# A change to a kernel

A Trainium2 kernel in raw Bass. Each change is traced through the code before it is run; then its result is given, and at the end why.

## The inputs

From the reference program:

~~~python
D_MODEL = 1024
BATCH = 1
SEQ = 2048
DEPTH = 2
A_EXPAND = 2
A_WIDTH = A_EXPAND * D_MODEL
A_GROUPS = 8
A_GROUP_DIM = A_WIDTH // A_GROUPS
CHUNK = 128
HEAD_DIM = 64
Q_HEADS = D_MODEL // HEAD_DIM
KV_HEADS = 2
Q_PER_KV = Q_HEADS // KV_HEADS
WINDOW = 128
ROPE_THETA = 10000.0
EPS = 1e-6
kernel_name = "yoco_gmlp_swa_sink_hybrid"
_drawn_inputs = setup_inputs
def setup_inputs(seed: int = 0) -> dict:
    key = jax.random.key(seed)
    ks = jax.random.split(key, 24)
    na = DEPTH // 2
    nb = DEPTH - na
    D = D_MODEL
    f32 = jnp.float32
    nrm = lambda k, shape, s: jax.random.normal(k, shape, f32) * s
    x = nrm(ks[0], (BATCH, SEQ, D), 1.0)
    c = nrm(ks[1], (BATCH, D), 1.0)
    positions = jnp.broadcast_to(jnp.arange(SEQ, dtype=jnp.int32)[None, :], (BATCH, SEQ))
    return {
        "x": x,
        "c": c,
        "positions": positions,
        "a_norm": 1.0 + nrm(ks[2], (na, D), 0.02),
        "a_ada_w": nrm(ks[3], (na, D, 3 * D), 0.5 * D ** -0.5),
        "a_ada_b": nrm(ks[4], (na, 3 * D), 0.01),
        "a_w_in": nrm(ks[5], (na, D, 3 * A_WIDTH), D ** -0.5),
        "a_ln_g": 1.0 + nrm(ks[6], (na, A_WIDTH), 0.02),
        "a_ln_b": nrm(ks[7], (na, A_WIDTH), 0.02),
        "a_w_s": nrm(ks[8], (na, A_GROUPS, CHUNK, CHUNK), CHUNK ** -0.5),
        "a_b_s": 1.0 + nrm(ks[9], (na, A_GROUPS, CHUNK), 0.02),
        "a_w_out": nrm(ks[10], (na, A_WIDTH, D), A_WIDTH ** -0.5),
        "kv_norm": 1.0 + nrm(ks[11], (D,), 0.02),
        "w_kv": nrm(ks[12], (D, 2 * KV_HEADS * HEAD_DIM), D ** -0.5),
        "b_norm": 1.0 + nrm(ks[13], (nb, D), 0.02),
        "b_ada_w": nrm(ks[14], (nb, D, 3 * D), 0.5 * D ** -0.5),
        "b_ada_b": nrm(ks[15], (nb, 3 * D), 0.01),
        "b_w_in": nrm(ks[16], (nb, D, 2 * Q_HEADS * HEAD_DIM), D ** -0.5),
        "b_sinks": nrm(ks[17], (nb, Q_HEADS), 0.5),
        "b_w_out": nrm(ks[18], (nb, Q_HEADS * HEAD_DIM, D), (Q_HEADS * HEAD_DIM) ** -0.5),
        "final_norm": 1.0 + nrm(ks[19], (D,), 0.02),
    }
def setup_inputs(seed=0):
    import zlib
    import numpy as np
    out = dict(_drawn_inputs(seed))
    spreads = {}
    factors = {'a_norm': 8.0,
     'a_ada_b': 8.0,
     'a_ln_g': 25.585,
     'a_ln_b': 24.779,
     'a_b_s': 8.0,
     'kv_norm': 25.763,
     'b_norm': 25.378,
     'b_ada_b': 8.0,
     'b_sinks': 64.0,
     'final_norm': 7.924}
    for name, (base, spread) in spreads.items():
        noise = np.random.default_rng([zlib.crc32(name.encode()), seed]).standard_normal(out[name].shape)
        drawn = base * np.exp(spread * noise) if base else spread * noise
        out[name] = __import__('jax').numpy.asarray(drawn.astype(out[name].dtype))
    for name, factor in factors.items():
        out[name] = (out[name] * factor).astype(out[name].dtype)
    return out
~~~

## The kernel

This version passes the check below. Parts that the changes do not touch are left out, as marked.

~~~python
import concourse.bass as bass
from concourse import mybir
from contextlib import ExitStack
F32 = mybir.dt.float32
F32R = mybir.dt.float32r
I32 = mybir.dt.int32
U32 = mybir.dt.uint32
ALU = mybir.AluOpType
ACT = mybir.ActivationFunctionType
AXIS_X = mybir.AxisListType.X
P = 128
D = 1024
SEQ = 2048
WIDTH = 2 * D
KT = D // P
T = 512
NG = SEQ // T
NC = T // P
GROUPS = 8
GD = WIDTH // GROUPS
FT = WIDTH // P
HEAD = 64
HEADS = D // HEAD
KVH = 2
EPS = 1e-6
BIG = -1e30
SCALE = HEAD ** -0.5
THETA = 10000.0
TWO_PI = 6.283185307179586
C1 = 6.28125
C2 = 0.0019350051879882812
C3 = TWO_PI - C1 - C2
MAGIC = 12582912.0
PI_BELOW = 3.1415925
U_V, U_UZ, U_AO, A_UNITS = 0, 8, 24, 32
FIRST_B = A_UNITS * NG
def b_order():
    units = []
    for i in range(NG):
        units.append(("kv", i, 0, 0))
        for n in range(4):
            for ku in range(2):
                units.append(("qz", i, n, ku))
        if i >= 1:
            for n in range(2):
                for ku in range(2):
                    units.append(("b", i - 1, n, ku))
    for ku in range(2):
        for n in range(2):
            units.append(("b", NG - 1, n, ku))
    return units
B_UNITS = b_order()
B_AT = {unit: ub for ub, unit in enumerate(B_UNITS)}
# ... lines 54 to 61 stand in the diff
        for s in range(count):
            slots.append(range(first + n * s // count, first + n * (s + 1) // count))
        first = edge
    return slots
SLOTS = b_slots()
ATT = NG * STEPS
def values_after(slot):
    return min(3, len(slot) - 1)
def unit_of(pc):
    return B_UNITS[pc // 8] + (pc % 8,) if 0 <= pc < B_PIECES else (None, 0, 0, 0, 0)
def by_halves(u):
    if u < FIRST_B:
        return u % 2 == 0 and u % A_UNITS != U_AO + 6
    kind, g, n, ku = B_UNITS[u - FIRST_B]
    return kind == "kv" or ku == 0 or (kind == "b" and n == 1 and g < NG - 1) or (kind == "qz" and n == 3 and g == 0)
def freed(u, hh):
    return 4 + 4 * hh if by_halves(u) else 8
def order(u, k):
    return (k % 4, k // 4) if by_halves(u) else (k // 2, k % 2)
SPLIT_UNITS = [("kv", 0, 0)] + [("qz", n, ku) for n in range(4) for ku in range(2)] \
    + [("b", n, ku) for n in range(2) for ku in range(2)]
SPLITS = 2 * len(SPLIT_UNITS)
SPLIT_STAGES = [(i, q) for i in range(NG) for q in ((1, 2) if i else ()) + (6, 7, 8, 9, 10)]
FIRST_GATED = 2 * SPLIT_UNITS.index(("b", 0, 0))
def split_at(i, q):
    return SPLIT_STAGES.index((i, q)) if (i, q) in SPLIT_STAGES else None
def splits_by(i, m):
    return sum(1 for s, (g, _) in enumerate(SPLIT_STAGES) if g <= i and s % 2 == m)
def split_landed(s):
    return 16 * sum(2 if SPLIT_UNITS[t // 2][0] == "qz" else 1 for t in range(s % 2, s + 1, 2))
def split_of(u, hh):
# ... lines 93 to 99 stand in the diff
        if by_halves(FIRST_B + pc // 8):
            return (kind, g, n, k - 4) if k >= 4 else (None, 0, 0, 0)
        return (kind, g, n, k // 2) if k % 2 == 1 else (None, 0, 0, 0)
    return None, 0, 0, 0
def query_at(pc):
    kind, g, n, j = column_at(pc)
    return (g, 2 * n + j) if kind == "qz" and j < 2 else None
def gate_at(pc):
    kind, g, n, j = column_at(pc)
    return (g, 2 * n + j - 2) if kind == "qz" and j >= 2 else None
def gates_at(pc):
    return [gate_at(last) for last in (pc - 1, pc) if gate_at(last) and (last % 8 == 7) == (last == pc)]
def keys_in(s):
    for g in range(NG):
        ready = 8 * B_AT[("kv", g, 0, 0)] + 9
        if SLOTS[s][values_after(SLOTS[s])] >= ready and (s == 0 or SLOTS[s - 1][values_after(SLOTS[s - 1])] < ready):
            return g
    return None
ROW_C, ROW_AN, ROW_KVN, ROW_BN, ROW_LNG, ROW_LNB, ROW_AB, ROW_BB = 0, 8, 16, 24, 32, 48, 64, 80
ROWS = 96
SMALL = 1536
def step_of(a):
    g, st = a // STEPS, a % STEPS
    hg, blk = st // 4, st % 4
    return g, hg, blk, hg // 2, 4 * hg
def yoco_kernel(nc, x, c, positions, a_norm, a_ada_w, a_ada_b, a_w_in, a_ln_g, a_ln_b, a_w_s, a_b_s,
                a_w_out, kv_norm, w_kv, b_norm, b_ada_w, b_ada_b, b_w_in, b_sinks, b_w_out,
                final_norm, out):
    ctx = ExitStack()
    with ctx:
        base = (nc.sbuf_base + 63) // 64 * 64
        ctx.enter_context(nc.sbuf_tensor("arena", [P, (nc.sbuf_bytes_remaining - 256) // 4], F32))
        limit = nc.sbuf_top
        here = [base]
        K = 1024
        def region(size):
            at = here[0]
            here[0] += size
            return at
        def place(name, at, shape, dt):
            return nc.alloc_sbuf_tensor_at(name, [P] + shape, dt, offset=at)
        raw_at, whi_at = region(16 * K), region(16 * K)
        h_at, y_at, v_at = region(32 * K), region(32 * K), region(32 * K)
        x_at, x1_at, gt, sp_at = region(16 * K), region(16 * K), region(16 * K), region(12 * K)
        ga_at = region(4 * K)
        raw = [place(f"w_raw{p}", raw_at + 8 * K * p, [4, 512], F32) for p in range(2)]
        whi = [place(f"w_hi{p}", whi_at + 8 * K * p, [4, 512], F32R) for p in range(2)]
        wlo = [place(f"w_lo{p}", raw_at + 8 * K * p, [4, 512], F32R) for p in range(2)]
        def as_kv(w):
            return w[:].rearrange("p a (b n) -> p (a b) n", b=2)
        h = place("h", h_at, [KT, 2, T], F32R)
        r = place("r", h_at, [KT, 2, T], F32R)
# ... lines 152 to 161 left out
        zg = place("zg", v_at, [KT, T], F32)
# ... lines 163 to 181 left out
        kw = place("kw", sp_at + 4 * K, [T], F32)
# ... lines 183 to 219 left out
        sc = small("sc", KT)
        sct = small("sct", KT)
        ga, sa, gb, sb_ = small("ga", KT), small("sa", KT), small("gb", KT), small("sb", KT)
# ... lines 223 to 240 left out
        xkd = nc.dram_tensor("kv_input", [NG, KT, P, 2, T], F32).ap()
        hbd = nc.dram_tensor("b_input", [NG, KT, P, 2, T], F32).ap()
        wsd = nc.dram_tensor("b_weights_split", [SPLITS, 2, P, 2, T], F32).ap()
        ozd = nc.dram_tensor("oz_kept", [NG - 1, KT, P, 2, T], F32).ap()
# ... lines 245 to 292 left out
        k_read, k_roped, rope_read, roped, q_lo = sem("k_read", 1), sem("k_roped", 1), sem("rope_read", 8), sem("roped", 8), sem("q_lo", 8)
# ... lines 294 to 318 left out
        def stage_of(i, kt):
            return (0, KT * i + kt) if i < NG - 1 else (kt % 2, (KT * i if kt % 2 == 0 else 0) + kt // 2)
# ... lines 321 to 328 left out
        @block.sync
        def _(sp):
            wa = a_w_in[0].rearrange("(k p) n -> p k n", p=P)
            wo = a_w_out[0].rearrange("(k p) n -> p k n", p=P)
            wkv = w_kv.rearrange("(k p) n -> p k n", p=P)
            wb = b_w_in[0].rearrange("(k p) n -> p k n", p=P)
            wbo = b_w_out[0].rearrange("(k p) n -> p k n", p=P)
            def a_half(u, hh):
                p, n = u % 2, u % A_UNITS
                there = raw[p][:, 2 * hh:2 * hh + 2]
                if n < U_UZ:
                    j, kt = n // 2, 4 * (n % 2) + 2 * hh
                    sp.dma_start(there, wa[:, kt:kt + 2, WIDTH + 512 * j:WIDTH + 512 * j + 512]) \
                        .then_inc(raw_in[2 * p + hh], 16)
                elif n < U_AO:
                    g, kt = (n - U_UZ) // 2, 4 * (n % 2) + 2 * hh
                    sp.dma_start(there[:, :, 0:GD], wa[:, kt:kt + 2, GD * g:GD * g + GD]) \
                        .then_inc(raw_in[2 * p + hh], 16)
                    sp.dma_start(there[:, :, GD:2 * GD], wa[:, kt:kt + 2, 2 * WIDTH + GD * g:2 * WIDTH + GD * g + GD]) \
                        .then_inc(raw_in[2 * p + hh], 16)
                else:
                    k, nn = (n - U_AO) // 2, n % 2
                    sp.dma_start(there, wo[:, 4 * k + 2 * hh:4 * k + 2 * hh + 2, 512 * nn:512 * nn + 512]) \
                        .then_inc(raw_in[2 * p + hh], 16)
            def b_half(u, hh):
                p = u % 2
                for m, w in ((0, whi[p]), (1, wlo[p])):
                    sp.dma_start(w[:, 2 * hh:2 * hh + 2].bitcast(F32), wsd[split_of(u, hh), m]) \
                        .then_inc(raw_in[2 * p + hh], 16)
            def load_split(s):
                m, (kind, n, ku), hh = s % 2, SPLIT_UNITS[s // 2], s % 2
                kt = 4 * ku + 2 * hh
                if s >= 2:
                    sp.wait_ge(split_out[m], 32 * (s // 2))
                if kind == "kv":
                    there, src = wsr[m][:].rearrange("p a (b n) -> p (a b) n", b=2), wkv[:, 4 * hh:4 * hh + 4, :]
                elif kind == "b":
                    there, src = wsr[m][:], wbo[:, kt:kt + 2, 512 * n:512 * n + 512]
                else:
                    there, src = wsr[m][:, :, 0:256], wb[:, kt:kt + 2, 256 * n:256 * n + 256]
                    sp.dma_start(wsr[m][:, :, 256:512], wb[:, kt:kt + 2, D + 256 * n:D + 256 * n + 256]) \
                        .then_inc(split_in[m], 16)
                sp.dma_start(there, src).then_inc(split_in[m], 16)
            def keep_split(s):
                sp.wait_ge(split_lo, s + 1)
                sp.dma_start(wsd[s, 0], wsh[s % 2][:].bitcast(F32)).then_inc(split_out[s % 2], 16)
                sp.dma_start(wsd[s, 1], wsl[s % 2][:].bitcast(F32)).then_inc(split_out[s % 2], 16)
            def a_stage(i, q):
# ... lines 377 to 392 stand in the diff
                        sp.wait_ge(piece_done, pieces(u - 2, freed(u - 2, hh)))
                    if u < FIRST_B:
                        a_half(u, hh)
                    else:
                        b_half(u, hh)
            def load_x(n):
                if n >= 1:
                    sp.wait_ge(xt_full, at("xt_full", n - 1, 8))
                sp.dma_start(xs[:], x[0, T * n:T * n + T, :].rearrange("(c p) d -> p c d", p=P)).then_inc(x_in, 16)
            def ada_piece(piece, kts=range(KT)):
                w = (a_ada_w if piece < 3 else b_ada_w)[0]
                for kt in kts:
                    n = KT * piece + kt
                    if n >= 4:
                        sp.wait_ge(ada_used, n - 3)
                    sp.dma_start(adw[:, n % 4, :], w[P * kt:P * kt + P, D * (piece % 3):D * (piece % 3) + D]) \
                        .then_inc(ada_in[n % 4], 16)
            def keep_turned(i, kt):
                m, _ = stage_of(i, kt)
                sp.wait_ge(turned, at("turned", i, kt + 1))
                sp.dma_start(xkd[i, kt], xks[m][:].bitcast(F32)).then_inc(xk_out[m], 16)
                sp.dma_start(hbd[i, kt], hbs[m][:].bitcast(F32)).then_inc(hb_out[m], 16)
            def load_turned(kept, out_, g, first, n, arrived):
                for m in range(2 if g == NG - 1 else 1):
                    sp.wait_ge(out_[m], 16 * (KT * (g + 1) if g < NG - 1 else (KT * g + 4, 4)[m]))
                sp.dma_start(r[:, first:first + n].bitcast(F32), kept[g, first:first + n].rearrange("k p a t -> p k a t")) \
                    .then_inc(arrived, 16)
            def load_xk(g, part):
                first, n = ((0, 4), (4, 2), (6, 2))[part]
                load_turned(xkd, xk_out, g, first, n, xk_in[part])
            def load_hb(g, part):
                load_turned(hbd, hb_out, g, 2 * part, 2, hb_in[part])
            def swap_halves(n):
                for q in range(4):
                    o = 32 * (q ^ 1)
                    sp.dma_start(zo[n % 2][32 * q:32 * q + 32, :], tt[n % 2][o:o + 32, :]).then_inc(sw_in[n % 2], 16)
            load_rows(sp, ROW_SOURCES[:4], rows_in[0])
            ada_piece(0, range(4))
            load_x(0)
            ada_piece(0, range(4, KT))
            ada_piece(1, range(2))
            unit(0)
            ada_piece(1, range(2, 5))
            unit(1)
            ada_piece(1, range(5, KT))
            for i in range(NG):
                first = A_UNITS * i
                if i >= 1:
# ... lines 441 to 462 left out
                else:
                    for n in range(2, 6):
                        unit(first + U_AO + n)
                    sp.wait_ge(tab_out, 16 * NG)
                sp.dma_start(x1[:], x[0, T * i:T * i + T, :].rearrange("(c p) d -> p c d", p=P)).then_inc(x1_in, 16)
                for n in range(2 if i else 6, 10):
                    unit(first + U_AO + n)
# ... lines 470 to 486 left out
            for s, slot in enumerate(SLOTS):
                a = s - PRO_SLOTS
                g, st = a // STEPS, a % STEPS
                if st == 0 and 0 <= a < ATT and g >= 1:
# ... lines 491 to 500 left out
                for k, pc in enumerate(slot):
# ... lines 502 to 521 left out
                    tile = query_at(pc - 1)
                    if tile is not None:
                        sp.wait_ge(rope_read, at("rope_read", tile[0], tile[1] + 1))
# ... lines 525 to 529 left out
                    keys = keys_in(s)
                    if keys is not None and k == values_after(slot):
# ... lines 532 to 534 left out
                    if kt is not None:
                        keep_turned(NG - 1, kt)
                    cnk = final_chunk(pc - 7)
                    if cnk is not None:
                        keep_y(sp, *cnk)
                    done = a - 3
                    if k == 2 and 0 <= done < ATT - STEPS and done % 4 == 3:
                        for m in range(2):
                            n = 2 * (done // 4) + m
                            sp.wait_ge(oz_lo, n + 1)
                            sp.dma_start(ozd[n // KT, n % KT], ozs[m][:].bitcast(F32)).then_inc(oz_out[m], 16)
            for pc in range(B_PIECES, B_PIECES + 8):
                cnk = final_chunk(pc - 7)
                if cnk is not None:
# ... lines 549 to 551 left out
        def _(pool):
# ... lines 553 to 587 left out
            def split(i, q):
                s = split_at(i, q)
                if s is None:
# ... lines 591 to 656 left out
            def tasks(pc):
                cnk = final_chunk(pc - 2)
                if cnk is not None:
# ... lines 660 to 662 left out
            for s, slot in enumerate(SLOTS):
                a = s - PRO_SLOTS
                if 0 <= a - 1 < ATT:
                    mask(a - 1)
                if 0 <= a < ATT:
                    normalise(a)
                for pc in slot:
                    tasks(pc)
            for pc in range(B_PIECES, B_PIECES + 6):
                tasks(pc)
        @block.scalar
        def _(act):
# ... lines 675 to 677 left out
            s_.activation(sct[:], vec[:, ROW_C:ROW_C + KT], ACT.Tanh, scale=0.5).then_inc(act_pro, 1)
# ... lines 679 to 684 left out
            def split(i, q):
                s = split_at(i, q)
                if s is None:
# ... lines 688 to 710 left out
            def h_round(n, kt):
# ... lines 712 to 715 left out
                elif n >= 2 and kt == 0:
                    act.wait_ge(hb_out[0], 16 * KT * (n - 1))
# ... lines 718 to 720 left out
            def turned_round(i, kt, b):
                m, before = stage_of(i, kt)
                act.wait_ge(t1_full, at("t1_full", i, kt + 1))
                if before:
                    act.wait_ge(xk_out[m], 16 * before)
                    act.wait_ge(hb_out[m], 16 * before)
# ... lines 727 to 739 left out
            for kt in range(KT):
                h_round(0, kt)
            for i in range(NG):
# ... lines 743 to 804 left out
                hi(first + U_AO + 6)
                hi(first + U_AO + 7)
                if i < NG - 1:
                    for kt in range(KT):
                        h_round(i + 1, kt)
                        if kt == 3:
                            hi(first + A_UNITS, (0,))
                        if kt == 5:
                            hi(first + A_UNITS, (1,))
                    hi(first + A_UNITS + 1)
            x1_squares(NG - 1)
            act.wait_ge(y_lo, at("y_lo", NG - 1, 16))
            oz_pairs = [0]
            def oz_round(a):
                g, hg = a // STEPS, a % STEPS // 4
                for m in range(2):
                    n = 2 * hg + m
                    act.wait_ge(o_done, a + 1)
                    if g < NG - 1:
                        if oz_pairs[0]:
                            act.wait_ge(oz_out[m], 16 * oz_pairs[0])
                        else:
                            act.wait_ge((xk_out, hb_out)[m][0], 16 * (KT * (NG - 1) + 4))
                        there = ozs[m]
                    else:
                        there = oz_tile(g, n)
                        if n >= 4:
                            act.wait_ge(piece_done, b_pieces(8 * B_AT[("b", g - 1, 1, 0)] + 8))
                        else:
                            act.wait_ge(s_full, a + 1)
                    s_.activation(there[:, 0, :], zg[:, n, :], ACT.Copy).then_inc(oz_hi, 1)
                if g < NG - 1:
                    oz_pairs[0] += 1
            def tasks(pc):
                kind, g, n, ku, k = unit_of(pc)
                if kind == "kv" and k == 7:
                    if g >= 1:
                        act.wait_ge(vf_shifted, g)
                    for cnk in range(NC):
                        if cnk < 3:
                            act.wait_ge(kv_full, at("kv_full", g, cnk + 1))
                        else:
                            act.wait_ge(piece_done, b_pieces(pc + 1))
                        s_.activation(kvf[:, cnk + 1, :], bank(cnk, 2 * P), ACT.Copy).then_inc(kv_copied, 1)
                tile = gate_at(pc)
                if tile is not None:
                    g1, m = tile
                    act.wait_ge(piece_done, b_pieces(pc + 1))
# ... lines 853 to 859 stand in the diff
                    if g2 >= 1:
                        act.wait_ge(s_full, STEPS * (g2 - 1) + 4 * (m // 2) + 4)
                    whole = wh[(8 * g2 + m) % 3]
                    s_.activation(qs[0:64, 2 * m, :], whole[0:64, :], ACT.Copy, scale=SCALE)
                    s_.activation(qs[64:P, 2 * m + 1, :], whole[64:P, :], ACT.Copy, scale=SCALE).then_inc(q_hi, 1)
                cnk = final_chunk(pc - 1)
                if cnk is not None:
                    act.wait_ge(bo_read, at("bo_read", cnk[0], cnk[1] + 5))
                    squares(xr_of(*cnk), ssq2[:, cnk[1]:cnk[1] + 1]).then_inc(x2_sq, 1)
                kt = turned_at(pc - 1)
                if kt is not None:
                    turned_round(NG - 1, kt, 4 + kt % 4)
            def kv_round(g, kh):
                rows_, cols_ = slice(64 * kh, 64 * kh + 64), slice(P + HEAD * kh, P + HEAD * kh + HEAD)
                act.wait_ge(d_f, at("d_f", g, kh + 1))
                s_.activation(ks[rows_, kh, 0, P:5 * P], kw[rows_, :], ACT.Copy)
                s_.activation(vst[:, 1:5, kh, 0:HEAD], kvf[:, 1:5, cols_], ACT.Copy)
                s_.activation(dst[:, :, kh, 0:HEAD], df[:], ACT.Copy).then_inc(kv_hi_done, 1)
            def kv_double(g, kh):
                here_, there = slice(64 * kh, 64 * kh + 64), slice(64 - 64 * kh, 128 - 64 * kh)
                act.wait_ge(kv_lo_done, at("kv_lo_done", g, kh + 1))
                s_.activation(ks[there, kh, :, P:5 * P], ks[here_, kh, :, P:5 * P].bitcast(F32), ACT.Copy) \
                    .then_inc(k_dup, 1)
            for s, slot in enumerate(SLOTS):
                a = s - PRO_SLOTS
                if 0 <= a - 1 < ATT:
                    act.wait_ge(pt_full, a)
                    if a >= 2:
                        act.wait_ge(pv_full, a - 1)
                    else:
                        act.wait_ge(xk_out[1], 16 * 4)
                        act.wait_ge(hb_out[1], 16 * 4)
                    s_.activation(pt[:, 0, :], bank(6), ACT.Copy).then_inc(pt_hi, 1)
                if 0 <= a < ATT:
                    act.wait_ge(m_ready, a + 1)
                    if a >= 2:
                        act.wait_ge(pt_full, a - 1)
                    for n in range(4):
                        last = s_.activation(pp[:, a % 2, n, :],
                                             ps[:, 2047 + 256 * n + P:2048 + 256 * n + 2 * P],
                                             ACT.Exp, bias=negm[:, a % 2, n:n + 1],
                                             accum_out=psum_[:, a % 2, n:n + 1])
                    last.then_inc(p_exp, 1)
                if 0 <= a < ATT:
                    if a % STEPS == 3:
# ... lines 905 to 911 stand in the diff
                        oz_round(a - 2)
                    if k == values_after(slot) and 0 <= a - 1 < ATT:
                        act.wait_ge(pv_full, a)
                        if a >= 2:
                            act.wait_ge(o_done, a - 1)
# ... lines 917 to 923 stand in the diff
                    kv_double(before, 0)
            for pc in range(B_PIECES, B_PIECES + 6):
                tasks(pc)
        @block.vector
        def _(dve):
            v = nc.vector
            def cols(row, n):
                return vec[:, row:row + n]
            dve.wait_ge(pe_pro, 1)
            v.tensor_copy(vec[:], bank(0, ROWS)).then_inc(dve_pro, 1)
            dve.drain()
            v.tensor_scalar(lngh[:], cols(ROW_LNG, FT), 0.5, None, ALU.mult)
            v.tensor_scalar(lnbh[:], cols(ROW_LNB, FT), 0.5, None, ALU.mult)
            dve.wait_ge(act_pro, 1)
            v.scalar_tensor_tensor(sct[:], sct[:], 1.0, cols(ROW_C, KT), ALU.add, ALU.mult)
            dve.drain()
            v.tensor_scalar(sc[:], sct[:], 0.5, None, ALU.mult)
            def ada_sum(piece):
                for kt in range(KT):
                    n = KT * piece + kt
                    dve.drain()
                    dve.wait_ge(ada_in[n % 4], 16 * (n // 4 + 1))
                    if kt == 0:
                        if piece >= 1:
                            dve.wait_ge(ada_mm, piece)
                        v.tensor_scalar(acc[:], adw[:, n % 4, :], sc[:, 0:1], None, ALU.mult) \
                            .then_inc(ada_used, 1)
                    else:
                        v.scalar_tensor_tensor(acc[:], adw[:, n % 4, :], sc[:, kt:kt + 1], acc[:],
                                               ALU.mult, ALU.add).then_inc(ada_used, 1)
            def ada_columns(b, col, row_bias, row_norm, g_dst, s_dst, signal=None):
                v.tensor_tensor(s_dst, bank(b, KT, col), cols(row_bias, KT), ALU.add)
                v.tensor_tensor(g_dst, bank(b, KT, col + KT), cols(row_bias + KT, KT), ALU.add)
                dve.drain()
                last = v.scalar_tensor_tensor(g_dst, g_dst, 1.0, cols(row_norm, KT), ALU.add, ALU.mult)
                if signal is not None:
                    last.then_inc(signal, 1)
                dve.drain()
            def x_scale(n):
                dve.wait_ge(x_rstd, at("x_rstd", n, 1))
                for cnk in range(NC):
                    last = v.tensor_scalar(xs[:, cnk, :], xs[:, cnk, :], x_rs[:, cnk:cnk + 1], None, ALU.mult)
                last.then_inc(x_norm, 1)
            def x1_scale(n):
                dve.wait_ge(x1_out, at("x1_out", n, 64))
                dve.wait_ge(x1_rstd, at("x1_rstd", n, 1))
                for cnk in range(NC):
                    last = v.tensor_scalar(x1[:, cnk, :], x1[:, cnk, :], r1[:, cnk:cnk + 1], None, ALU.mult)
# ... lines 972 to 981 left out
            for kt in range(KT):
# ... lines 983 to 1017 left out
            def gate_split(i, q):
                s = split_at(i, q)
                if s is None or s < FIRST_GATED:
# ... lines 1021 to 1141 left out
            def rope_end(n, whole, done):
                dve.wait_ge(sw_in[n % 2], 64 * (n // 2 + 1))
                dve.drain()
                v.tensor_tensor(whole[:], whole[:], zo[n % 2][:], ALU.add).then_inc(done, 1)
            def kv_shift(g, kh):
                cols_ = slice(P + HEAD * kh, P + HEAD * kh + HEAD)
                if g == 0:
                    dve.wait_ge(zeroed, 1)
                else:
                    done = STEPS * (g - 1) + 8 * kh + 8
                    dve.wait_ge(s_full, done)
                    dve.wait_ge(pv_full, done)
                    dve.nop(nofuse=True)
                    v.tensor_copy(ks[:, kh, :, 0:P], ks[:, kh, :, 4 * P:5 * P].bitcast(F32))
                    v.tensor_copy(vst[:, 0, kh, :], vst[:, 4, kh, :].bitcast(F32))
                dve.wait_ge(kv_copied, at("kv_copied", g, 4))
                v.tensor_tensor(df[:], kvf[:, 1:5, cols_], kvf[:, 0:4, cols_], ALU.subtract).then_inc(d_f, 1)
            def kv_rest(g, kh):
                rows_, cols_ = slice(64 * kh, 64 * kh + 64), slice(P + HEAD * kh, P + HEAD * kh + HEAD)
                dve.wait_ge(kv_hi_done, at("kv_hi_done", g, kh + 1))
                v.tensor_tensor(ks[rows_, kh, 1, P:5 * P], kw[rows_, :], ks[rows_, kh, 0, P:5 * P].bitcast(F32),
                                ALU.subtract)
                v.tensor_tensor(vst[:, 1:5, kh, HEAD:P], kvf[:, 1:5, cols_], vst[:, 1:5, kh, 0:HEAD].bitcast(F32),
                                ALU.subtract)
                v.tensor_tensor(dst[:, :, kh, HEAD:P], df[:], dst[:, :, kh, 0:HEAD].bitcast(F32), ALU.subtract) \
                    .then_inc(kv_lo_done, 1)
            def oz_rest(a):
                g, hg = a // STEPS, a % STEPS // 4
                for m in range(2):
                    n = 2 * hg + m
                    there = ozs[m] if g < NG - 1 else oz_tile(g, n)
                    dve.wait_ge(oz_hi, at("oz_hi", g, n + 1))
                    v.tensor_tensor(there[:, 1, :], zg[:, n, :], there[:, 0, :].bitcast(F32), ALU.subtract) \
                        .then_inc(oz_lo, 1)
            def tasks(pc):
                kind, g, n, cnk = column_at(pc)
                if kind == "b":
                    dve.wait_ge(piece_done, b_pieces(pc + 1))
                    if n == 0 and cnk == 0:
                        dve.wait_ge(*((xr_in, 16 * (g + 1)) if g < NG - 1 else (xl_in, 32)))
                    b, half = cnk + (4 if g == NG - 1 and n == 1 else 0), slice(512 * n, 512 * n + 512)
                    dve.drain()
                    v.tensor_tensor(xr_of(g, cnk)[:, half], xr_of(g, cnk)[:, half], bank(b), ALU.add) \
                        .then_inc(bo_read, 1)
                kind, g, n, ku, k = unit_of(pc)
                if kind == "kv" and k == 5 and g >= 1:
                    v.tensor_copy(kvf[:, 0, P:2 * P], kvf[:, 4, P:2 * P]).then_inc(vf_shifted, 1)
                for gz, m in gates_at(pc):
                    dve.wait_ge(zb_tanh, at("zb_tanh", gz, m + 1))
                    v.scalar_tensor_tensor(zg[:, m, :], zg[:, m, :], 1.0, bank(2 + m % 2), ALU.add, ALU.mult) \
                        .then_inc(zg_done, 1)
                tile = query_at(pc)
                if tile is not None:
# ... lines 1195 to 1205 stand in the diff
                    dve.drain()
                    dve.wait_ge(q_hi, at("q_hi", g3, m + 1))
                    v.scalar_tensor_tensor(qs[64:P, 2 * m, :], whole[0:64, :], SCALE,
                                           qs[0:64, 2 * m, :].bitcast(F32), ALU.mult, ALU.subtract)
                    v.scalar_tensor_tensor(qs[0:64, 2 * m + 1, :], whole[64:P, :], SCALE,
                                           qs[64:P, 2 * m + 1, :].bitcast(F32), ALU.mult, ALU.subtract) \
                        .then_inc(q_lo, 1)
                if pc == 4:
                    x1_scale(NG - 1)
                kt = turned_at(pc - 2)
                if kt is not None:
                    turned_rest(NG - 1, kt, 4 + kt % 4)
                cnk = final_chunk(pc - 4)
                if cnk is not None:
                    q, k = cnk
                    if q == 0 and k == 0:
                        dve.wait_ge(fn_in, 16)
                    dve.wait_ge(x2_rstd, at("x2_rstd", q, k + 1))
                    v.scalar_tensor_tensor(xr_of(q, k), xr_of(q, k), r2[:, k:k + 1], fn[:],
                                           ALU.mult, ALU.mult).then_inc(final, 1)
            def gated_output(a):
                g, hg, blk, kh, h0 = step_of(a)
                f0 = h0 // 2
                dve.wait_ge(o_low, a + 1)
                high = ps[0:64, 3584:4096].rearrange("p (m e q) -> p m e q", m=2, e=2)
                v.tensor_tensor(obt[0:64], high[:, :, 0, :], ot[0:64], ALU.add)
                v.tensor_tensor(obt[64:P], high[:, :, 1, :], ot[64:P], ALU.add)
                dve.drain()
                gated = zg[:, f0:f0 + 2, P * blk:P * blk + P]
                v.scalar_tensor_tensor(gated, obt[:], 0.5, gated, ALU.mult, ALU.mult).then_inc(o_done, 1)
            for s, slot in enumerate(SLOTS):
                a = s - PRO_SLOTS
                if 0 <= a < ATT:
                    g, hg, blk, kh, h0 = step_of(a)
                    at_ = a % 2
                    both = ps[:, 2048:3072].rearrange("p (h k) -> p h k", h=4)
                    dve.wait_ge(s_full, a + 1)
                    dve.nop(nofuse=True)
                    v.copy_predicated(both[:, :, P:2 * P], prev[:, None, :].bitcast(U32).broadcast_to([P, 4, P]),
                                      both[:, :, 0:P])
                    dve.drain()
                    if g == 0 and blk == 0:
                        v.tensor_tensor(both[:, :, P:2 * P], both[:, :, P:2 * P],
                                        bias0[:, None, :].broadcast_to([P, 4, P]), ALU.add)
                        dve.drain()
                    v.tensor_copy(both[:, :, P - 1:P], sinks[:, h0:h0 + 4, None])
                    dve.drain()
                    v.tensor_reduce(negm[:, at_, :], both[:, :, P - 1:2 * P], AXIS_X, ALU.max, negate=True) \
                        .then_inc(m_ready, 1)
# ... lines 1255 to 1261 stand in the diff
                    if k == 0:
# ... lines 1263 to 1270 stand in the diff
                            elif a % STEPS == 3:
# ... lines 1272 to 1279 stand in the diff
                        dve.nop(nofuse=True)
                        rope_start(6, 9 * now, kw, k_read)
                if before is not None:
                    kv_rest(before, 0)
                if now is not None:
                    kv_shift(now, 0)
            for pc in range(B_PIECES, B_PIECES + 6):
                tasks(pc)
        @block.tensor
        def _(pe):
            t_ = nc.tensor
            def split3(dst_, stat, mov, start, stop):
                t_.matmul(dst_, stat[0], mov[0], start=start, stop=False)
                t_.matmul(dst_, stat[0], mov[1], start=False, stop=False)
                return t_.matmul(dst_, stat[1], mov[0], start=False, stop=stop)
            pe.wait_ge(pool_pro, 1)
            for k in range(2):
                pe.wait_ge(rows_in[k], 16 * 4)
            t_.transpose(bank(0, ROWS), rows[0:ROWS, :], ident[0:ROWS, 0:ROWS]).then_inc(pe_pro, 1)
            def ada_columns(piece, b, col):
                pe.wait_ge(ada_used, KT * (piece + 1))
                for m in range(KT):
                    last = t_.matmul(bank(b, 1, col + m), acc[:, P * m:P * m + P], ones[:, 0:1],
                                     start=True, stop=True)
                last.then_inc(ada_mm, 1)
            def ada_rows(piece, b):
                pe.wait_ge(ada_used, KT * (piece + 1))
                for n in range(2):
                    last = t_.matmul(bank(b + n), ones[:], acc[:, 512 * n:512 * n + 512], start=True, stop=True)
                last.then_inc(ada_mm, 1)
            def x_transposes(n, kt):
                b = kt % 4 if n else 4 + kt % 4
                if kt == 0:
                    pe.wait_ge(x_norm, at("x_norm", n, 1))
                if kt >= 4:
                    pe.wait_ge(h_hi, at("h_hi", n, kt - 3))
                elif n >= 1:
                    pe.wait_ge(ao_read, at("ao_read", n - 1, kt + 1))
                for cnk in range(NC):
                    last = t_.transpose(bank(b, P, P * cnk), xs[:, cnk, P * kt:P * kt + P], ident[:])
                last.then_inc(xt_full, 1)
            def x1_transposes(i, kt, b):
                pe.wait_ge(x1_norm, at("x1_norm", i, 1))
                if i == NG - 1:
                    if kt == 2:
                        pe.wait_ge(k_read, 1)
                    elif kt >= 4:
# ... lines 1327 to 1335 left out
            ada_columns(1, 0, P + KT)
            for kt in range(4, KT):
# ... lines 1338 to 1350 left out
            def unit(u, piece, bank_free=None, after=None):
                for k in range(8):
                    j, hh = order(u, k)
                    if k in ((0, 4) if by_halves(u) else (0, 1)):
                        pe.wait_ge(w_lo, 2 * u + hh + 1)
                    if hh == 0 and bank_free is not None:
                        bank_free(j)
                    for m in range(2):
                        last = piece(j, 2 * hh + m)
                    last.then_inc(piece_done, 1)
                    if after is not None:
                        after(k)
            def feature(u, ku, b, tile):
                p = u % 2
                def piece(j, k):
                    kt = 4 * ku + k
                    return split3(bank(b + j), (whi[p][:, k, P * j:P * j + P], wlo[p][:, k, P * j:P * j + P]),
                                  (tile[:, kt, 0, :], tile[:, kt, 1, :]), kt == 0, kt == KT - 1)
# ... lines 1369 to 1377 left out
            for i in range(NG):
                first = A_UNITS * i
                def v_slab(j):
# ... lines 1381 to 1385 left out
                    for ku in range(2):
                        u = first + U_V + 2 * j + ku
                        pe.wait_ge(h_lo, at("h_lo", i, 4 * ku + 4))
                        unit(u, token(u, 0, lambda k: h[:, 4 * ku + k], ku == 0, ku == 1),
                             bank_free if ku == 0 else None)
                v_slab(0)
                if i == 0:
# ... lines 1393 to 1399 left out
                    ada_columns(4, 6, KT)
# ... lines 1401 to 1406 left out
                for g in range(GROUPS):
# ... lines 1408 to 1414 left out
                    for ku in range(2):
                        u = first + U_UZ + 2 * g + ku
                        unit(u, feature(u, ku, 0, h), bank_free if ku == 0 else None)
# ... lines 1418 to 1431 left out
                for ku in range(4):
                    pe.wait_ge(y_lo, at("y_lo", i, 4 * ku + 4))
                    for n in range(2):
# ... lines 1435 to 1445 left out
                        unit(u, token(u, 4 * n, lambda k: y_hl[ku % 2][:, k], ku == 0, ku == 3),
# ... lines 1447 to 1498 left out
            def start_free(kind, g, n, j):
# ... lines 1500 to 1516 left out
                elif j < 2:
                    pe.wait_ge(p_exp, ATT)
                elif j == 2:
                    pe.wait_ge(pt_lo, ATT)
                else:
                    pe.wait_ge(o_done, ATT)
            def kv_piece(u, g, kt):
# ... lines 1524 to 1529 left out
                for cnk in range(NC):
# ... lines 1531 to 1533 left out
                    last = split3(bank(cnk, 2 * P), (r[:, kt, 0, tok], r[:, kt, 1, tok]),
                                  (as_kv(whi[p])[:, kt, :], as_kv(wlo[p])[:, kt, :]), kt == 0, kt == KT - 1)
                    if kt == KT - 1 and cnk < NC - 1:
# ... lines 1537 to 1566 left out
            for s, slot in enumerate(SLOTS):
                a = s - PRO_SLOTS
                keys = keys_in(s)
                if 0 <= a < ATT:
                    logits(a)
                if 0 <= a - 1 < ATT:
                    p_transposes(a - 1)
                for k, pc in enumerate(slot):
                    b_piece(pc)
                    kt = turned_at(pc)
                    if kt is not None:
                        x1_transposes(NG - 1, kt, 4 + kt % 4)
                    if k == values_after(slot):
                        if keys is not None:
                            k_transposes(keys, a)
                        if 0 <= a - 1 < ATT:
# ... lines 1583 to 1599 left out
~~~

## The check

Each version is built for the chip and then run in the instruction-level simulator with its race detector on. The run must end, and the outputs must be finite and agree with the reference within bounds. A version can fail by a data race, a semaphore race, a deadlock, NaN or inf, wrong values, a read of memory that it has not written, or a refusal by the build. The simulator fills memory that was never written with NaN and refuses most reads of bytes that still belong to an earlier tile.

## Change 1, to the kernel above

~~~diff
--- before.py
+++ after.py
@@ -54,8 +54,9 @@
 UNITS = FIRST_B + len(B_UNITS)
 B_PIECES = 8 * len(B_UNITS)
 PRO_SLOTS, STEPS, TAIL_SLOTS = 6, 16, 7
+ROPE_LAG = 6
 def b_slots():
-    edges = [30, 118, 208, 308, B_PIECES - 28, B_PIECES]
+    edges = [32, 120, 208, 308, B_PIECES - 28, B_PIECES]
     slots, first = [], 0
     for edge, count in zip(edges, [PRO_SLOTS] + [STEPS] * NG + [TAIL_SLOTS]):
         n = edge - first
@@ -93,7 +94,7 @@
     kind, g, n, ku = B_UNITS[u - FIRST_B]
     return 2 * SPLIT_UNITS.index((kind, n, ku)) + hh
 def turned_at(pc):
-    return (pc - 8) // 3 if pc >= 8 and pc % 3 == 2 and pc < 8 + 3 * KT else None
+    return (pc - 10) // 3 if pc >= 10 and pc % 3 == 1 and pc < 10 + 3 * KT else None
 def column_at(pc):
     kind, g, n, ku, k = unit_of(pc)
     if kind in ("qz", "b") and ku == 1:
@@ -377,16 +378,16 @@
                 first = A_UNITS * i
                 if q >= 1:
                     unit(first + 2 * q)
+                s = split_at(i, q - 2)
+                if s is not None:
+                    keep_split(s)
+                if q >= 1:
+                    unit(first + 2 * q + 1)
                 s = split_at(i, q)
                 if s is not None:
                     if i == 0:
                         sp.wait_ge(ada_used, 6 * KT)
                     load_split(s)
-                if q >= 1:
-                    unit(first + 2 * q + 1)
-                s = split_at(i, q - 1)
-                if s is not None:
-                    keep_split(s)
             def unit(u):
                 for hh in range(2):
                     if u >= 2:
@@ -853,7 +854,7 @@
                     if g1 >= 1:
                         act.wait_ge(oz_lo, at("oz_lo", g1 - 1, m + 1))
                     s_.activation(zg[:, m, :], bank(2 + m % 2), ACT.Tanh, scale=0.5).then_inc(zb_tanh, 1)
-                tile = query_at(pc - 4)
+                tile = query_at(pc - ROPE_LAG - 1)
                 if tile is not None:
                     g2, m = tile
                     act.wait_ge(roped, at("roped", g2, m + 1))
@@ -905,7 +906,7 @@
                         kv_round(a // STEPS, 1)
                     elif a % STEPS == 4:
                         kv_double(a // STEPS, 1)
-                before = keys_in(s - 1) if s else None
+                before = keys_in(s - 2) if s >= 2 else None
                 for k, pc in enumerate(slot):
                     tasks(pc)
                     if k == 1 and 0 <= a - 2 < ATT and (a - 2) % 4 == 3:
@@ -917,7 +918,7 @@
                         low = ps[64:P, 3584:4096].rearrange("p (m e q) -> p m e q", m=2, e=2)
                         s_.activation(ot[0:64], low[:, :, 0, :], ACT.Copy)
                         s_.activation(ot[64:P], low[:, :, 1, :], ACT.Copy).then_inc(o_low, 1)
-                    if before is not None and k == 2:
+                    if before is not None and k == 1:
                         act.wait_ge(k_roped, at("k_roped", before, 1))
                         kv_round(before, 0)
                 if before is not None:
@@ -1195,11 +1196,11 @@
                     g3, m = tile
                     dve.wait_ge(piece_done, b_pieces(pc + 1))
                     rope_start(m % 2, 9 * g3 + 1 + m, wh[(8 * g3 + m) % 3], rope_read)
-                tile = query_at(pc - 3)
+                tile = query_at(pc - ROPE_LAG)
                 if tile is not None:
                     g3, m = tile
                     rope_end(9 * g3 + 1 + m, wh[(8 * g3 + m) % 3], roped)
-                tile = query_at(pc - 5)
+                tile = query_at(pc - ROPE_LAG - 2)
                 if tile is not None:
                     g3, m = tile
                     whole = wh[(8 * g3 + m) % 3]
@@ -1255,7 +1256,10 @@
                 if 0 <= a - 1 < ATT:
                     dve.wait_ge(pt_hi, a)
                     v.tensor_tensor(pt[:, 1, :], bank(6), pt[:, 0, :].bitcast(F32), ALU.subtract).then_inc(pt_lo, 1)
-                before = keys_in(s - 1) if s else None
+                if 0 <= a - 2 < ATT:
+                    gated_output(a - 2)
+                last_keys = keys_in(s - 1) if s else None
+                before = keys_in(s - 2) if s >= 2 else None
                 now = keys_in(s)
                 for k, pc in enumerate(slot):
                     tasks(pc)
@@ -1263,8 +1267,6 @@
                         if 0 <= a < ATT:
                             dve.wait_ge(p_exp, a + 1)
                             v.reciprocal(rden[:, at_, :], psum_[:, at_, :]).then_inc(r_ready, 1)
-                        if 0 <= a - 2 < ATT:
-                            gated_output(a - 2)
                         if 0 <= a < ATT:
                             if a % STEPS == 2:
                                 kv_shift(a // STEPS, 1)
@@ -1272,8 +1274,8 @@
                                 kv_rest(a // STEPS, 1)
                     if k == 2 and 0 <= a - 2 < ATT and (a - 2) % 4 == 3:
                         oz_rest(a - 2)
-                    if k == 0 and before is not None:
-                        rope_end(9 * before, kw, k_roped)
+                    if k == 2 and last_keys is not None:
+                        rope_end(9 * last_keys, kw, k_roped)
                     if k == values_after(slot) and now is not None:
                         dve.wait_ge(kt_full, now + 1)
                         dve.wait_ge(cs_in, at("cs_in", now, 16))
~~~

### Trace

1. Hunks in order.
 - `ROPE_LAG = 6`; the first two edges go from 30, 118 to 32, 120 (slot contents of attention groups 0 and 1 and the prologue).
 - `turned_at`: pieces 10, 13, ..., 31 instead of 8, ..., 29 (banks 4 to 7, `turned`, `xk_out`, `hb_out`).
 - `a_stage`: `keep_split` of stage q-2 now follows the first unit; `load_split` follows the second unit (`split_in`, `split_out`, `split_lo`).
 - ACT: query copy at lag 7 instead of 4; `kv_round(.., 0)` two slots after the keys, at k == 1, and `kv_double(.., 0)` at the end of that slot.
 - DVE: `rope_end` at lag 6, low half of queries at lag 8; `gated_output(a - 2)` before the tasks; key `rope_end` in the slot after the keys at k == 2; `kv_rest` two slots after.

2. Unit positions. Units: g0 has kv at 0 and qz from 8; g1 has kv at 72, qz from 80, b from 144; g2 has kv at 176, qz from 184, b from 248; g3 has kv at 280, qz from 288, b(2) from 352, b(3) from 384. `B_PIECES` is 416, edges 32, 120, 208, 308, 388, 416. The query tiles arrive at 17, 19, 33, 35, 49, 51, 68, 69 in g0 (n = 3 goes by halves), then at 89, 91, 105, 107, 121, 123, 137, 139; at 193, 195, ...; and at 297, 299, 313, 315, 329, 331, 345, 347.

3. Are the queries ready before `logits`? The low part is at arrival + 8. Group 0: 27 against 32; tile 3 at 43 against step 4 at 54; tile 5 at 59 against 76; tile 7 at 77 against 98. Group 1: 99 against 120; tile 7 at 147 against 186. Group 2: 203 against 208. Group 3: 299 + 8 = 307 against 308, the tightest: DVE runs `tasks(307)` in the last slot before it waits for `s_full` 49. Tile 3 there is 323 against 328, tile 5 is 339 against 348, tile 7 is 355 against 368. No wait cycle arises.

4. Does the three-way handshake hold? DVE `roped` at +6, ACT waits `roped` at +7 and gives `q_hi`, DVE waits `q_hi` at +8. Each waits for an earlier piece of the other. ACT also waits `s_full` before overwriting `qs`: g1 tile 6 at 144 needs 16, and step 15 starts at 114. Closed.

5. Buffers `wh[(8g+m) % 3]`: tile 0 is finished at 25, tile 3 starts at 35; tile 4 at 57, tile 7 at 69; g0 tile 7 at 77, its next user is g1 tile 2 at 105. DVE waited for `q_hi` before each reuse, so ACT's read is over.

6. Buffers `tt`, `zo` and `sw_in[n % 2]`: `rope_end(n)` must precede `rope_start(n + 2)` on DVE, or two swaps share a semaphore in flight; the Trainium skill's DMA page warns that such a count can fill from a later transfer. Prologue slots begin at 0, 5, 10, 16, 21, 26. Keys of g0 have ready 9; slot 1 shows pc 8 and slot 2 shows 13, so s = 2. Key n = 0 ends in slot 3 at k == 2, after `tasks(18)`; n = 2 starts in `tasks(19)`. One piece of margin, ordered by program order.

7. Same for the later groups. Group 0 slots begin 32, 37, ..., 76, 81, 87, 92: ready 81, slot st 8 gives 79, st 9 gives 84. Key n = 9 ends at 89; n = 11 starts at 91. Group 1: ready 185, st 12 (186) gives 189; end at 193, n = 20 starts at 195. Group 2: ready 289, st 13 (289) gives 292; slot 14 begins at 295, end at 297, n = 29 starts at 299. Before the keys, n = 7 ends at 74 and the key n = 9 starts at 84. Closed in each group.

8. Are keys ready for the next group's first logits? `kv_round` and `kv_rest` run in slots 4; st 11; st 14; st 15 (301 to 307). The last ends just before a = 48. There ACT gives `kv_hi_done` at k == 1, DVE `kv_rest` follows the slot, ACT `kv_double` waits for that, and only then do slot-48 waits come. `df` is written by `kv_shift(now, 0)` and read two slots later; `kv_shift(.., 1)` comes at st 2 of the next group. After st 15 the next use is a = 50, so no overwrite.

9. Moved `gated_output(a - 2)`. It waits `o_low` a - 1, which ACT gives in slot a - 1 at `values_after`; that needs `pv_full` a - 1 and `o_done` a - 2, the latter from DVE's slot a - 1. No dependency on slot a's tasks. The `drain` separates `obt` and `zg` from their DVE writers; the Trainium skill's vector page warns that a same-engine read right after the write can be stale. Bank 7 is read only after ACT's read, and `o_done` now comes earlier. Group 3 hg 3 gates land at 349 and 351, before a = 60's output. In the tail slots of four, `o_done` 64 comes at the start of 392 to 395, while PE's fourth bank waits at piece 395. Closed.

10. Turned tiles: kt = 2 (bank 6) at piece 16 still follows the key transposes at piece 13, so the wait on `k_read` is met. kt = 7 at 31 is followed by ACT at 32 and DVE at 33, at the edge and one past it as formerly at 29, 30, 31. Bank 4 and 5 were last used at 22 and 25, before `logits(0)`. `x1_scale` at pc 4 precedes.

11. Split stages. At q = 8, i = 0: `unit(16)`, keep s0 (waits `split_lo` 1), `unit(17)`, load s2 (waits `split_out[0]` 32). The keep of s - 2 is thus issued before the load that waits for it. For i = 1, s5 at q = 1 needs s3, kept at i = 0, q = 11; s6 needs s4, kept at q = 12. Does q = 12 occur? The calls stand in left-out lines; yet units 2 to 25 come in pairs 2q, 2q+1, and the printed `for n in range(2, 6)` starts after `U_AO + 1`, i.e. unit 25 = 2*12 + 1. That fits a call with q = 12.

12. Could the later load block? It comes after `unit(2q+1)`, which needs only pieces of unit 2q-1. Where ACT and Pool call `split(i, q)` is left out, so that order cannot be settled; nothing printed makes them need it before unit 2q-1 ends. The keep waits one stage longer after its load than before, which gives the splitting engines more room.

13. Weighing. No fault follows from the printed lines. The riskiest access is the reuse of `tt[0]`, `zo[0]` by n = 2 right after key n = 0; it is closed by `if k == 2 and last_keys is not None` coming before `tasks(19)`. The residual risk is a hang from the split stages if the unseen calls differ. The forecast is a pass.

Verdict before the run: it passes the check (chance of passing: 82 in 100).

### Result

The version passed the check. It also gave the right result on a Trainium2 chip.

## Why change 1 passed

A near version failed with a data race:

~~~text
RaceCondition: Single-core race (core 0)
READ(zo0_99) without proper synchronization with prior op WRITE(zo0_99) that updates sw_in0 to 80, but this READ only waited on sw_in0 >= 64. The prior op is SDMA packets on HWDGE queue of SP (qSPDynamicHW) engines 0,1,2,3,4,5,6,7,8,9,10,11,12,13,14,15 (#642 on engine 0).
Prior Instruction I-1225 :  SP DMACopy wait:S[rope_read]>=2 out=[dt.float32@zo0_99_set:[[512, 32], [1, 512]]] in=[dt.float32@tt0_97_set+16384:[[512, 32], [1, 512]]] queue=qSPDynamicHW mode=Copy oob_is_err=True cce_op=AluOpType.bypass single_packet=False ant_dge_precooked=False  update:S[sw_in0]+=16
[cut]
~~~

From that version to this one:

~~~diff
--- before.py
+++ after.py
@@ -1275,5 +1275,5 @@
                     if k == 2 and 0 <= a - 2 < ATT and (a - 2) % 4 == 3:
                         oz_rest(a - 2)
-                    if k == len(slot) - 1 and last_keys is not None:
+                    if k == 2 and last_keys is not None:
                         rope_end(9 * last_keys, kw, k_roped)
                     if k == values_after(slot) and now is not None:
~~~

The closest place is the half-swap of the key rotation. `zo[n % 2]`, `tt[n % 2]` and `sw_in[n % 2]` are shared by rotations n and n + 2. `rope_end` waits only for `64 * (n // 2 + 1)`, so it must precede DVE's `rope_start` of n + 2.

Prologue slots begin at 0, 5, 10, 16, 21 and 26, and `keys_in` picks slot 2. Key n = 0 therefore ends in the slot of pieces 16 to 20. With `if k == 2 and last_keys is not None` it ends after `tasks(18)`. `tasks(19)` starts n = 2, and SP swaps it only after `rope_read` 2.

The near version used `k == len(slot) - 1`, piece 20, after that start. SP could then issue the n = 2 swap into `zo[0]`. The message shows this: the write waits for `rope_read` at least 2 and takes `sw_in0` to 80, while the read waited only for 64.

The deciding rule comes from the code and the message: a wait for 64 does not order a read against the write that gives 80. The Trainium skill's DMA page adds that increments of two in-flight DMAs on one semaphore can fill one count. Later key rotations end at 89, 193 and 297, before starts at 91, 195 and 299.

The trace in hindsight. Steps 6 and 7 decided it, naming the very pair that raced in the near version: key n = 0 and query n = 2. One sentence of step 12 is false: the keep does not wait a stage longer after its load. The old code issued units 2q+1, 2q+2 and 2q+3 between `load_split` of stage q and its keep, and the new code issues units 2q+2, 2q+3 and 2q+4, so both come one unit later and the distance stays three units. The outcome does not rest on it. Recounted: piece 18 against 19, then 89, 193, 297 against 91, 195, 299; the query low parts reach 307 against the edge at 308. Step 11 inferred the call with q = 12 from printed unit ranges, and step 12 rested on left-out ACT and Pool calls of `split(i, q)`. The pass, in the simulator and on the chip, settles that the split stages do not hang.

To carry over. When a change moves the end of a transfer whose buffer and semaphore alternate by `n % 2`, list the pieces where n ends and n + 2 starts, for every group. Check that the end stands first in the waiting engine's program order.
